# A change to a kernel

A Trainium2 kernel in raw Bass. Each change is traced through the code before it is run; then its result is given, and at the end why.

## The inputs

From the reference program:

~~~python
D_MODEL = 2048
BATCH = 1
SEQ = 256
DEPTH = 1
GRID_W = 64
CTX_LEN = 256
Q_BLOCK = 128
HEAD_DIM = 128
BRANCH_W = 512
N_BRANCHES = 4
MIX_W = N_BRANCHES * BRANCH_W
A_HEADS = 4
A_KV_HEADS = 2
B_HEADS = 4
NA_KH = 8
NA_KW = 16
C_HEADS = 4
C_KV_HEADS = 2
WINDOW = 128
D_HEADS = 4
MLA_KV_RANK = 512
MLA_NOPE = 128
MLA_ROPE = 64
MLA_V = 128
MLA_QK = MLA_NOPE + MLA_ROPE
ROPE_THETA = 10000.0
EPS = 1e-6
IN_SPLITS = (
    A_HEADS * HEAD_DIM, A_KV_HEADS * HEAD_DIM, A_KV_HEADS * HEAD_DIM, BRANCH_W,
    B_HEADS * HEAD_DIM, B_HEADS * HEAD_DIM, B_HEADS * HEAD_DIM, BRANCH_W,
    C_HEADS * HEAD_DIM, C_KV_HEADS * HEAD_DIM, C_KV_HEADS * HEAD_DIM, BRANCH_W,
    D_HEADS * MLA_QK, MLA_KV_RANK, MLA_ROPE, BRANCH_W,
)
IN_COLS = sum(IN_SPLITS)
PLE_DIM = 256
SSM_HEAD_DIM = 64
SSM_INNER = D_MODEL
SSM_HEADS = SSM_INNER // SSM_HEAD_DIM
SSM_GROUPS = 4
SSM_STATE = 128
SSM_CONV = 4
SSM_CHUNK = 128
SSM_HPG = SSM_HEADS // SSM_GROUPS
ATT_HEAD_DIM = 64
FFN_CONV = 3
def setup_inputs(seed=0):
    out = dict(first_inputs(seed))
    for name, value in second_inputs(seed + 1).items():
        if name != "x":
            out[name + "_2"] = value
    return out
def setup_inputs(seed=0):
    import zlib
    import numpy as np
    out = dict(_drawn_inputs(seed))
    spreads = {}
    factors = {'ctx': 3.539,
     'norm_g': 8.0,
     'b_ada': 8.0,
     'a_q_g': 8.0,
     'a_k_g': 8.0,
     'b_q_g': 8.0,
     'b_k_g': 8.0,
     'b_rpb': 8.0,
     'c_q_g': 8.0,
     'c_k_g': 8.0,
     'c_sink': 8.0,
     'd_q_g': 8.0,
     'd_k_g': 8.0,
     'd_kv_g': 8.0,
     'd_w_uk': 6.962,
     'attn_norm_g_2': 3.142,
     'conv_b_2': 28.072,
     'd_skip_2': 200.0,
     'ssm_norm_g_2': 37.776,
     'q_norm_g_2': 67.683,
     'k_norm_g_2': 8.0,
     'sinks_2': 200.0,
     'ffn_norm_g_2': 13.317,
     'ffn_conv_b_2': 13.267,
     'ple_norm_g_2': 200.0,
     'ple_post_g_2': 200.0}
    for name, (base, spread) in spreads.items():
        noise = np.random.default_rng([zlib.crc32(name.encode()), seed]).standard_normal(out[name].shape)
        drawn = base * np.exp(spread * noise) if base else spread * noise
        out[name] = __import__('jax').numpy.asarray(drawn.astype(out[name].dtype))
    for name, factor in factors.items():
        out[name] = (out[name] * factor).astype(out[name].dtype)
    return out
~~~

## The kernel

This version passes the check below. Parts that the changes do not touch are left out, as marked.

~~~python
from contextlib import ExitStack
import numpy as np
import concourse.bass as bass
from concourse import mybir
F32 = mybir.dt.float32
FR = mybir.dt.float32r
I32 = mybir.dt.int32
ALU = mybir.AluOpType
ACT = mybir.ActivationFunctionType
AX = mybir.AxisListType.X
P = 128
D = 2048
NT = 2
# ... lines 14 to 64 left out
        self.eng, self.sem, self.n, self.extra = eng, sem, 0, None
# ... lines 66 to 75 left out
def bcast(ap, *dims):
    return ap.to_broadcast([P, *dims])
def build(nc, a, out):
    ctx = ExitStack()
    with ctx:
        BASE = 16512
        def at(name, off, shape, dt=F32):
            return nc.alloc_sbuf_tensor_at(name, list(shape), dt, offset=BASE + 4 * off)
        def sem(name):
            return ctx.enter_context(nc.semaphore(name))
# ... lines 86 to 99 left out
        GW = [at(f"gate_w{i}", o, [P, 1024]) for i, o in enumerate((40960, 47936))]
        GACC = [at(f"gate_acc{i}", o, [P, W]) for i, o in enumerate((41984, 48960, 22528, 25152))]
# ... lines 102 to 126 left out
        H = at("h", 43008, [P, NT, D])
        GATE = at("gate", 47104, [P, D])
        XN = at("xn", 20480, [P, NT, D])
        JUNK = at("junk", 24576, [P, D])
        Z = at("z", 16384, [P, NT, D])
        Q2 = at("q2", 20480, [P, NT, D])
        KV2 = at("kv2", 24576, [P, NT, 1024])
        XBC = at("xbc", 31744, [P, 24, 256])
        CV = at("conv_tmp", 37888, [P, 2, 4, 256])
        CVE = at("conv_tanh", 39936, [P, 2, 4, 256])
        ZE = at("z_tanh", 41984, [P, NT, W])
        SQ2 = at("sq2", 41984, [P, 1024])
        DTF = at("dt_features", 47104, [P, 256])
        RT2 = at("rope_tmp2", 47104, [P, 4, 64])
        XST = at("xs_t", 12288, [P, NT, D])
# ... lines 142 to 148 stand in the diff
        S2 = at("small2", 49152, [P, 848])
        KC2 = at("const2", 50000, [P, 5 * P])
        FRQ = at("freq", 50640, [P, 8])
        XDEC = at("x_dec", 31744, [P, D])
        PREV = at("prev_t", 33792, [P, D])
        QT2 = at("qt2", 12288, [P, 16, 256])
        KT2 = at("kt2", 31744, [P, 8, 2, 256])
        PR2 = at("probs2", 35840, [P, 2, 512])
        PT2 = at("probs_t2", 36864, [P, 2, 512])
        IDR = at("ident_r", 41984, [P, P], FR)
        MKR = at("swa_mask_r", 42112, [P, 256], FR)
        KDUP = [at(f"k_dup{t}", o, [P, 8, P]) for t, o in enumerate((4096, 7168))]
        JUNK3 = at("junk3", 48128, [P, W])
        AG = at("acc_g", 47104, [P, 4, 256])
        AU = at("acc_u", 48128, [P, 4, 256])
# ... lines 164 to 170 left out
        bank = [ctx.enter_context(nc.psum_tensor(f"bank{i}", [P, 512], F32)) for i in range(8)]
        rpb_dram = nc.dram_tensor("rpb_rows_dram", (64, 4 * 7 * P), F32).ap()
        DTR = ST[:, 480:544].rearrange("p (t h) -> p t h", t=NT)
        DT_V, DT_T, DT_L, DT_E, DT, ADT = (S2[:, o:o + 64].rearrange("p (t h) -> p t h", t=NT)
# ... lines 175 to 181 left out
        DT_EA, CS, DL, NSINK = S2[:, 424:456], S2[:, 648:744], S2[:, 744:776], S2[:, 264:296]
# ... lines 183 to 204 left out
        pt_copied = sem("pt_copied")
        pv_done = sem("pv_done")
        o_done = sem("o_done")
        hd_ready = sem("heads_ready")
        ht = sem("heads_t")
        ht_copied = sem("heads_t_copied")
        se_exp = sem("tanh_ready")
        s_start, s_rows, s_x, s_ctx = sem("start_loads"), sem("row_loads"), sem("x_load"), sem("ctx_load")
        s_ct, s_ctc, s_silc = sem("ct_psum"), sem("ct_copied"), sem("silu_c")
        ada_in = [sem(f"ada_loaded{i}") for i in range(ADA_RING)]
        ada_used, mod_out = sem("ada_used"), sem("mod_rows_out")
        gw_in = [sem(f"gate_w_loaded{i}") for i in range(2)]
        gw_used, s_gc, s_gcols, s_ones = sem("gate_w_used"), sem("gate_cols_psum"), sem("gate_cols"), sem("ones_set")
        s_colp, s_cols, s_modc = sem("cols_psum"), sem("cols_ready"), sem("mod_cols_psum")
        s_rpb, s_rpbz, s_tab, s_bm = (sem("rpb_stored"), sem("rpb_rows_loaded"), sem("tables1"), sem("bias_loaded"))
# ... lines 220 to 226 stand in the diff
        seg_in, seg_ps, seg_e, m_ready = sem("seg_in"), sem("seg_psum"), sem("seg_exp"), sem("m_ready")
        y_mm, y_out = sem("y_products"), sem("y_added")
        cv_ready, cve_ready = sem("conv_ready"), sem("conv_tanh")
        s_ang, s_sin = sem("angles"), sem("sines")
        s_fc, s_fct, s_fcc = sem("ffn_rows"), sem("ffn_cols_psum"), sem("ffn_cols")
        g_ready, e_ready, ff_ready, ff_hi, ff_lo = (sem("ffn_g"), sem("ffn_exp"), sem("ffn_product"),
                                                    sem("ffn_hi"), sem("ffn_lo"))
# ... lines 234 to 240 stand in the diff
        dt_rows, dt_t = sem("dt_rows"), sem("dt_transposed")
        kd_scaled = sem("kd_scaled")
        s_dq = sem("d_query_squares")
        s_mr = sem("swa_mask")
        s_p, s_pg, s_out = sem("p_loaded"), sem("ple_gain"), sem("out_stored")
        block = ctx.enter_context(nc.Block())
        N_IN1, J_IN1 = 0, 8
        N_KV, J_KV = N_IN1 + 15 * 8, J_IN1 + 15
        N_O1, J_O1 = N_KV + 4, J_KV + 2
        N_IN2, J_IN2 = N_O1 + 32, J_O1 + 4
        N_O2, J_O2 = N_IN2 + 16 * 8 + 1, J_IN2 + 17
        N_UP, J_UP = N_O2 + 64, J_O2 + 4
        N_DN, J_DN = N_UP + 22 * 8, J_UP + 22
        N_PP, J_PP = N_DN + 4 * 22, J_DN + 4
        N_PG, J_PG = N_PP + 4, J_PP + 4
# ... lines 256 to 270 left out
        GATE_AT = {n: g for g, n in enumerate(8 * jj + i for jj in (1, 4, 5, 8) for i in range(8))}
# ... lines 272 to 332 left out
                return kd((blk + 2) % 4)[:, j, lo:lo + n]
            if blk < 2:
                return PC[:, blk, PCC[m] + j * P + lo:PCC[m] + j * P + lo + n]
            c = COL[m] + 512 + j * P + lo
            return PX[:, blk - 2, c:c + n]
        def query_rows(m, h, t, lo, n):
            hd = 192 if m == "D" else P
            c = COL[m] + h * hd + lo
            return PX[:, t, c:c + n]
        def head_groups1(m):
            parts = ((0, P, QT, KT), (P, 64, QTR, KTR)) if m == "D" else ((0, P, QT, KT),)
            for lo, n, qt, kt in parts:
                for k in range(2):
                    yield ([query_rows(m, 2 * k + i, t, lo, n) for i in range(2) for t in range(NT)],
                           qt[0:n, 2 * k:2 * k + 2, :])
# ... lines 348 to 354 stand in the diff
        Q_GROUPS = [([Q2[:, t, (2 * k + i) * P:(2 * k + i + 1) * P] for i in range(2) for t in range(NT)],
                     QT2[:, 2 * k:2 * k + 2, :]) for k in range(8)]
        K_GROUPS = [([KDUP[t][:, 2 * k + i, :] for i in range(2) for t in range(NT)], k) for k in range(4)]
        HT1 = {}
        n_ht = 0
        for m in MIX:
# ... lines 361 to 367 stand in the diff
        def norm_rounds(gain, base=0):
            return [([XN[:, t, (2 * r + i) * P:(2 * r + i + 1) * P] for i in range(2) for t in range(NT)],
                     [(256 * i, 256 * i + 256, COLS[:, gain + 2 * r + i:gain + 2 * r + i + 1], None) for i in range(2)],
                     base + 512 * r) for r in range(8)]
        def row_rounds(src, gain, base):
            return [([src[:, t, (2 * r + i) * P:(2 * r + i + 1) * P] for i in range(2) for t in range(NT)],
                     [(256 * i, 256 * i + 256, COLS[:, gain + 2 * r + i:gain + 2 * r + i + 1], None) for i in range(2)]
                     if gain is not None else [(0, 512, None, None)], base + 512 * r)
                    for r in range(src.shape[2] // 256)]
        ROUNDS = {
            R_X: [([H0N[:, t, k * P:(k + 1) * P] for t in range(NT)] + [CX[:, t, k * P:(k + 1) * P] for t in range(NT)],
                   [(256 * w, 256 * w + 256, SB[:, k, w:w + 1], BB[:, k, w:w + 1]) for w in range(2)], 512 * k)
                  for k in range(KD)],
            R_KV: [([PX[:, t, CKV + k * P:CKV + (k + 1) * P] for t in range(NT)]
                    + [PC[:, t, 2048 + k * P:2048 + (k + 1) * P] for t in range(NT)],
# ... lines 383 to 385 left out
            R_O2: row_rounds(Y, 64, 0) + row_rounds(Q2, None, 4096),
# ... lines 387 to 442 left out
        def _(g):
# ... lines 444 to 487 left out
            for o, name in enumerate(("d_q_g", "d_k_g")):
# ... lines 489 to 500 left out
            roots(SSQ["D"], 24, 192)
            g.wait_ge(rstd, 6)
            for tt in range(4):
                col = SSQ["D"] + 8 + 4 * tt
                own(nc.gpsimd.tensor_tensor(kd(tt), kd(tt), ST[:, col:col + 4].rearrange(
                    "p (h d) -> p h d", d=1).to_broadcast([P, 4, 192]), ALU.mult))
                nc.gpsimd.tensor_tensor(kd(tt), kd(tt), G1D[:, 192:384].rearrange(
                    "p (h d) -> p h d", h=1).to_broadcast([P, 4, 192]), ALU.mult).then_inc(kd_scaled, 1)
            g.wait_ge(o_done, 32)
            g.dma_start(H[:, :, :], a["x"][0].rearrange("(t p) n -> p t n", p=P)).then_inc(s_h, 16)
            g.dma_start(KC2[:, :], a["const"][:, K_SWA:K_SWA + 5 * P]).then_inc(s_t5, 16)
            g.dma_start(FRQ[:, :], a["const"][:, K_FREQ:K_FREQ + 8]).then_inc(s_t5, 16)
            for o, name, n in ((0, "dt_bias_2", 32), (32, "a_log_2", 32), (64, "d_skip_2", 32), (96, "sinks_2", 32),
                               (128, "q_norm_g_2", 64), (192, "k_norm_g_2", 64)):
                g.dma_start(S2[:, o:o + n], a[name][0].partition_broadcast(P)).then_inc(s_t5, 16)
            g.dma_start(POS[:, :], a["positions_2"]).then_inc(s_t5, 16)
# ... lines 517 to 543 stand in the diff
                y = Y[:, t, :].rearrange("p (g d) -> p g d", g=4)
                nc.gpsimd.tensor_tensor(y, y, ST[:, 120 + 4 * t:124 + 4 * t].rearrange(
                    "p (h d) -> p h d", d=1).to_broadcast([P, 4, 512]), ALU.mult).then_inc(y_scaled, 1)
            g.wait_ge(pv_done, 32 + 24)
            g.dma_start(FROW[:, 0, :], a["ffn_conv_w_2"][0:128, :]).then_inc(s_fc, 16)
            g.dma_start(FROW[:, 1, :], a["ffn_conv_w_2"][128:256, :]).then_inc(s_fc, 16)
            g.dma_start(FROW[0:8, 2, :], a["ffn_conv_w_2"][256:264, :]).then_inc(s_fc, 16)
            g.dma_start(FROW[8:96, 2, :], a["ffn_conv_b_2"]).then_inc(s_fc, 16)
            roots_h()
            g.wait_ge(ff_ready, 11)
            g.dma_start(PIN[:, :, :], a["p_2"].rearrange("(t p) n -> p t n", p=P)).then_inc(s_p, 16)
            roots_h()
            g.dma_start(PG[:, :], a["ple_post_g_2"][0].partition_broadcast(P)).then_inc(s_pg, 16)
            roots(34, 2, D)
            g.wait_ge(s_pg, 16)
        @block.scalar
        def _(act):
            own = Chain(act, a_own)
            def hi(n, slot, size, count):
# ... lines 563 to 567 left out
                nc.scalar.activation(whi[:, slot, 0:size], raw[:, slot, 0:size], ACT.Copy).then_inc(hi_ready, 1)
# ... lines 569 to 571 left out
            def copy(dst, src):
                return nc.scalar.activation(dst, src, ACT.Copy)
# ... lines 574 to 589 left out
            def one_round(first, k):
                r, (_, pieces, place) = first + k, ROUNDS[first][k]
                act.wait_ge(tr, r + 1)
                if pieces[0][3] is not None and r % 2 == 1:
                    if r >= 2:
                        act.wait_ge(xl_ready, r - 1)
                    for c0, c1, scale, shift in pieces:
                        ins = nc.scalar.activation(TMP[:, 1, c0:c1], round_bank(r)[:, c0:c1], ACT.Identity, scale=scale,
                                                   bias=shift)
                    own(ins)
                    copy(XH[:, place:place + 512], TMP[:, 1, :]).then_inc(xh_ready, 1)
                    return
                for c0, c1, scale, shift in pieces:
                    dst, src = XH[:, place + c0:place + c1], round_bank(r)[:, c0:c1]
                    if scale is None:
                        ins = copy(dst, src)
                    elif shift is None:
                        ins = nc.scalar.activation(dst, src, ACT.Copy, scale=scale)
                    else:
                        ins = nc.scalar.activation(dst, src, ACT.Identity, scale=scale, bias=shift)
# ... lines 610 to 631 left out
            def groups(first, todo):
                for k, (src, dst) in enumerate(todo, first):
# ... lines 634 to 638 left out
                    copy(dst, b).then_inc(ht_copied, 1)
            def prob(u, s_of, width, nh, sink, buf):
# ... lines 641 to 643 left out
                for i in range(nh):
                    ins = nc.scalar.activation(buf[:, u % 2, i * width:(i + 1) * width],
                                               bank[u % 2][:, i * width:(i + 1) * width], ACT.Exp,
                                               bias=NM[:, u % 4, i:i + 1], scale=s_of, accum_out=SM[:, u % 4, i:i + 1])
                if sink:
                    ins = nc.scalar.activation(ES[:, u % 4, 0:nh], MX[:, u % 4, 0:nh], ACT.Exp)
                ins.then_inc(ex_done, 1)
            def copy_pt(u, buf):
# ... lines 652 to 654 left out
                copy(buf[:, u % 2, :], bank[2 + u % 2][:, :]).then_inc(pt_copied, 1)
# ... lines 656 to 670 left out
            nc.scalar.activation(CE[0:32, :], CROW[0:32, :], ACT.Tanh, scale=0.5).then_inc(se_exp, 1)
# ... lines 672 to 679 left out
            for n in range(N_ADA):
                if n % 8 == 7:
# ... lines 682 to 684 left out
                    copy(MOD[:, col:col + W], ada_bank(j)[:, :]).then_inc(evac, 1)
# ... lines 686 to 694 left out
            def out_in1(j):
# ... lines 696 to 700 left out
                for tt in range(nt):
                    dst = PX[:, tt, c:c + w] if tt < NT else PC[:, tt - NT, pc:pc + w]
                    ins = copy(dst, banks_of(j)[tt][:, 0:w])
                ins.then_inc(evac, 1)
            def gate_exp(m, k):
                act.wait_ge(sums, k)
                nc.scalar.activation(SQ[:, :].rearrange("p (t n) -> p t n", t=NT),
                                     PX[:, :, GCOL[m]:GCOL[m] + 512], ACT.Tanh, scale=0.5).then_inc(se_exp, 1)
# ... lines 709 to 714 left out
            def attend1(m):
                groups(HT1[m], head_groups1(m))
                u0 = 8 * MIX.index(m)
                scale = S192 if m == "D" else S128
                prob(u0, scale, 512, 1, m == "C", PR)
                for u in range(u0, u0 + 8):
                    if u + 1 < u0 + 8:
                        prob(u + 1, scale, 512, 1, m == "C", PR)
# ... lines 723 to 733 left out
            def out_kv(j):
                for tt in range(4):
                    b = banks_of(j)[tt]
                    if j == J_KV:
                        ins = copy(kd(tt)[:, :, 0:P], b[:, :].rearrange("p (h d) -> p h d", h=4))
                    else:
                        ins = copy(vd(tt), b[:, :])
# ... lines 741 to 746 left out
            def gate_rows(j):
                if j == J_O1:
                    for k in range(4):
                        act.wait_ge(s_gp, k + 1)
                        copy(GATE[:, k * W:(k + 1) * W], bank[(2, 3, 6, 7)[k]][:, :]).then_inc(s_gt, 1)
            phase(N_O1, N_IN2, gate_rows, job_squares(J_O1, JUNK), R_O1)
            job_squares(J_O1, JUNK)(J_O1 + 3, 3)
            def out_in2(j):
                c, w, kind = JOBS2[j - J_IN2]
                b = banks_of(j)
                if kind == "N":
                    copy(DTF[0:32, :], b[0][0:32, 0:256]).then_inc(dt_rows, 1)
                    return
                if kind == "F":
                    for i in range(4):
                        ins = copy(XBC[:, (c - 2048) // P + i, :], b[i][:, 0:256])
                    ins.then_inc(evac, 1)
                    return
                for t in range(NT):
# ... lines 766 to 769 left out
                    else:
                        dst = KV2[:, t, c - 7200:c - 7200 + w]
                    ins = copy(dst, b[t][:, 0:w])
                ins.then_inc(evac, 1)
            def later_in2(j, back):
                c, w, kind = JOBS2[j - J_IN2]
                if w == 32 and back == 3:
                    act.wait_ge(dt_t, 1)
                    copy(DTR, banks_of(j)[1][:, 0:64].rearrange("p (t h) -> p t h", t=NT)).then_inc(evac, 1)
                if w == 32 and back == 5:
                    act.wait_ge(s_dt_v, 1)
                    own(nc.scalar.activation(DT_E, DT_T, ACT.Exp))
                    nc.scalar.activation(DT_EA, S2[:, 32:64], ACT.Exp)
                    nc.scalar.activation(DT_L, DT_E, ACT.Ln, bias=1.0).then_inc(s_dt_a, 1)
                if w == 32 and back == 6:
                    act.wait_ge(s_ang, 1)
                    nc.scalar.activation(SIN, ANG, ACT.Sin)
                    nc.scalar.activation(COS, ANG2, ACT.Sin).then_inc(s_sin, 1)
                if c < 2048 and back == 3:
                    act.wait_ge(evac, j + 1)
                    if c:
                        act.wait_ge(z_done, c // W)
                    nc.scalar.activation(ZE[:, :, :], Z[:, :, c:c + W], ACT.Tanh, scale=0.5).then_inc(se_exp, 1)
                if kind == "F" and back == 6:
                    q = (c - 2048) // W
                    act.wait_ge(cv_ready, q + 1)
                    nc.scalar.activation(CVE[:, q % 2], CV[:, q % 2], ACT.Tanh, scale=0.5).then_inc(cve_ready, 1)
            phase(N_IN2, N_O2, out_in2, later_in2, R_IN2)
            later_in2(J_O2 - 1, 3)
# ... lines 799 to 804 stand in the diff
                b = bank[k % 2][:, :].rearrange("p (a c) -> p a c", a=2)
# ... lines 806 to 826 stand in the diff
                if 9 <= b < 15:
                    qk_copy(2 * b - 18)
                    qk_copy(2 * b - 17)
            act.wait_ge(y_mm, 16)
            copy(IDR[:, :], ID[:, :])
            copy(MKR[:, 0:256], KC2[:, 0:256]).then_inc(s_mr, 1)
            for t in range(NT):
                for g4 in range(4):
                    act.wait_ge(y_out, 4 * t + g4 + 1)
                    ins = nc.scalar.activation(TMP[:, 0, :], Y[:, t, g4 * W:(g4 + 1) * W], ACT.Square,
                                               accum_out=ST[:, 120 + 4 * t + g4:121 + 4 * t + g4])
                    if t * 4 + g4 < 7:
                        own(ins)
            ins.then_inc(group_sums, 1)
            def prob2(u):
# ... lines 842 to 848 left out
            phase(N_O2, N_UP, lambda j: None, job_squares(J_O2, JUNK), R_O2)
            job_squares(J_O2, JUNK)(J_O2 + 3, 3)
            for n in range(N_UP + 2, N_UP + 16):
# ... lines 852 to 854 left out
                if n == N_UP + 14:
                    act.wait_ge(g_ready, 1)
                    nc.scalar.activation(EG[:, :, :], AG[:, :, :], ACT.Tanh, scale=0.5).then_inc(e_ready, 1)
            with act.Fori(0, 10) as i:
                for k in range(16):
                    n = N_UP + 16 + k
                    hi(i * 16 + n, n % RING, 1024, i * 64 + 16 * (n // RING + 1))
                    if k == 7:
                        act.wait_ge(ff_ready, i + 1)
                        copy(XH[:, bass.ds(i * 1024 + 4096, 1024)].rearrange("p (c t) -> p c t", c=4),
                             EG[:, :, :]).then_inc(ff_hi, 1)
                    if k == 14:
                        act.wait_ge(g_ready, i + 2)
                        act.wait_ge(ff_lo, i + 1)
                        nc.scalar.activation(EG[:, :, :], AG[:, :, :], ACT.Tanh, scale=0.5).then_inc(e_ready, 1)
# ... lines 870 to 872 left out
            copy(XH[:, 14336:15360].rearrange("p (c t) -> p c t", c=4), EG[:, :, :]).then_inc(ff_hi, 1)
# ... lines 874 to 880 left out
            def out_pp(j):
                b = banks_of(j)
                c = (j - J_PP) * W
                for t in range(NT):
                    ins = copy(PE_[:, t, c:c + W], b[t][:, :])
# ... lines 886 to 889 left out
            def out_pg(j):
                if j > J_PG:
                    act.wait_ge(evac, j)
                for t in range(NT):
                    ins = nc.scalar.activation(SG[:, t, :], banks_of(j)[t][:, :], ACT.Tanh, scale=0.5)
# ... lines 895 to 897 left out
        def _(dve):
            own = Chain(dve, v_own)
            tt_, ts_, stt = nc.vector.tensor_tensor, nc.vector.tensor_scalar, nc.vector.scalar_tensor_tensor
            def lo(n, slot, size):
# ... lines 902 to 904 left out
                tt_(wlo[:, slot, 0:size], raw[:, slot, 0:size], whi[:, slot, 0:size].bitcast(F32),
# ... lines 906 to 929 left out
            def one_round(first, k):
                r, (_, pieces, place) = first + k, ROUNDS[first][k]
                dve.wait_ge(xh_ready, r + 1)
                if pieces[0][3] is not None and r % 2 == 0:
                    if r >= 2:
                        dve.wait_ge(xl_ready, r - 1)
                    for c0, c1, scale, shift in pieces:
                        ins = ts_(TMP[:, r % 2, c0:c1], round_bank(r)[:, c0:c1], scale, shift, ALU.mult, ALU.add)
                    own(ins)
                if pieces[0][3] is not None:
                    tt_(XL[:, place:place + 512], TMP[:, r % 2, :], XH[:, place:place + 512].bitcast(F32),
                        ALU.subtract).then_inc(xl_ready, 1)
                    return
                for c0, c1, scale, _ in pieces:
                    lo_, hi_ = XL[:, place + c0:place + c1], XH[:, place + c0:place + c1].bitcast(F32)
                    src = round_bank(r)[:, c0:c1]
                    if scale is None:
                        ins = tt_(lo_, src, hi_, ALU.subtract)
                    else:
                        ins = stt(lo_, src, scale, hi_, ALU.mult, ALU.subtract)
# ... lines 950 to 953 left out
            def heads3(ap, nh):
                return ap.rearrange("p (h d) -> p h d", h=nh)
            def per_head(col, nh, hd):
                return ST[:, col:col + nh].rearrange("p (h d) -> p h d", d=1).to_broadcast([P, nh, hd])
            def over_heads(ap, nh):
                return ap.rearrange("p (h d) -> p h d", h=1).to_broadcast([P, nh, ap.shape[1]])
            def squares(src, col, scratch):
                nh, hd = src.shape[1], src.shape[2]
                q = heads3(scratch[:, 0:nh * hd], nh)
                own(tt_(q, src, src, ALU.mult))
                own(nc.vector.tensor_reduce(ST[:, col:col + nh], q, AX, ALU.add))
            def scale_heads(src, col, gains):
                own(tt_(src, src, per_head(col, src.shape[1], src.shape[2]), ALU.mult))
                h = 0
                for n, gain in gains:
                    ins = tt_(src[:, h:h + n, :], src[:, h:h + n, :], over_heads(gain, n), ALU.mult)
                    h += n
                own(ins)
            def rope(src, cos, sin, tmp):
# ... lines 973 to 975 left out
                v = [heads3(tmp[:, k, 0:nh * n], nh) for k in range(4)]
                tt_(v[0], x1, c, ALU.mult)
                tt_(v[1], x2, s, ALU.mult)
                tt_(v[2], x1, s, ALU.mult)
                own(tt_(v[3], x2, c, ALU.mult))
                tt_(x1, v[0], v[1], ALU.subtract)
                own(tt_(x2, v[2], v[3], ALU.add))
# ... lines 983 to 999 left out
            def mod_columns(i):
# ... lines 1001 to 1003 left out
                def pair(cols):
                    return cols.rearrange("p (k w) -> p k w", w=1).to_broadcast([P, 4, 2])
                own(tt_(sb, b[:, 0], pair(MCOL_B[:, 16 + 4 * i:20 + 4 * i]), ALU.add))
                tt_(bb, b[:, 1], pair(MCOL_B[:, 4 * i:4 * i + 4]), ALU.add)
# ... lines 1008 to 1028 left out
            def gate_columns():
                dve.wait_ge(s_gc, 1)
                own(tt_(GCOLS, bank[7][:, 0:32].rearrange("p (k w) -> p k w", w=2)[:, :, 0], GCOL_B, ALU.add))
# ... lines 1032 to 1034 left out
            def qk_parts(m):
                nk = KVH[m]
                if m == "D":
                    return ([(heads3(PX[:, t, D0:D0 + 768], 4), 4, SSQ[m] + 4 * t, t) for t in range(NT)]
                            + [(kd(tt), 0, SSQ[m] + 8 + 4 * tt, tt if tt < NT else None) for tt in range(4)])
                return ([(heads3(PX[:, t, COL[m]:COL[m] + 512 + nk * P], 4 + nk), 4, SSQ[m] + (4 + nk) * t, t)
                         for t in range(NT)]
                        + [(heads3(PC[:, t, PCC[m]:PCC[m] + nk * P], nk), 0, SSQ[m] + (4 + nk) * NT + nk * t, None)
# ... lines 1043 to 1059 left out
            def negmax(u, nh, width, scale, masked, nsink):
                dve.wait_ge(sc_done, u + 1)
                if masked is not None:
                    cols, mask = masked
                    own(tt_(cols, cols, mask, ALU.add))
                own(nc.vector.tensor_reduce(MX[:, u % 4, 0:nh],
                                            bank[u % 2][:, :].rearrange("p (h k) -> p h k", h=nh), AX, ALU.max))
                if nsink is None:
                    ts_(NM[:, u % 4, 0:nh], MX[:, u % 4, 0:nh], -scale, None, ALU.mult).then_inc(nm_ready, 1)
                    return
                own(stt(NM[:, u % 4, 0:nh], MX[:, u % 4, 0:nh], -scale, nsink, ALU.mult, ALU.min))
                tt_(MX[:, u % 4, 0:nh], NM[:, u % 4, 0:nh], nsink, ALU.subtract).then_inc(nm_ready, 1)
            def denominator(u, nh, sink):
                dve.wait_ge(ex_done, u + 1)
                if sink:
                    own(tt_(SM[:, u % 4, 0:nh], SM[:, u % 4, 0:nh], ES[:, u % 4, 0:nh], ALU.add))
# ... lines 1076 to 1105 left out
            def later_in1(j, back):
# ... lines 1107 to 1131 left out
                if jj == 13:
                    if back == 3:
                        dve.wait_ge(evac, j + 1)
                    if back in (3, 4, 5, 6):
                        squares(heads3(LATENT[back - 3], 1), 36 + back - 3, SQ)
# ... lines 1137 to 1182 left out
            def out_o1(j):
# ... lines 1184 to 1188 left out
                for t in range(NT):
                    ins = tt_(TMP[:, t, :], banks_of(j)[t][:, :], GATE[:, c:c + W], ALU.mult)
                own(ins)
                ins = tt_(H[:, :, c:c + W], H[:, :, c:c + W], TMP[:, :, :], ALU.add)
# ... lines 1193 to 1201 left out
            def dt_part(back):
                if back == 3:
                    dve.wait_ge(s_t5, 9 * 16)
                    dve.wait_ge(evac, J_IN2 + 2)
                    own(tt_(DT_V, DTR, S2[:, 0:32].rearrange("p (a h) -> p a h", a=1).to_broadcast([P, NT, 32]),
                            ALU.add))
                    own(ts_(DT_T, DT_V, -1.0, None, ALU.mult))
                    tt_(DT_T, DT_T, DT_V, ALU.min).then_inc(s_dt_v, 1)
# ... lines 1210 to 1219 left out
                if back == 5:
                    own(ts_(ANG, ANG, 3.1415925, -3.1415925, ALU.min, ALU.max))
                    own(ts_(ANG2, ANG, -1.0, None, ALU.mult))
                    own(tt_(ANG2, ANG2, ANG, ALU.min))
                    ts_(ANG2, ANG2, float(np.pi / 2), None, ALU.add).then_inc(s_ang, 1)
                if back == 7:
                    dve.wait_ge(s_dt_a, 1)
                    own(stt(DT, DT_V, 0.0, DT_L, ALU.max, ALU.add))
                    stt(ADT, DT, -1.0, DT_EA.rearrange("p (a h) -> p a h", a=1).to_broadcast([P, NT, 32]),
                        ALU.mult, ALU.mult).then_inc(s_dt_v, 1)
                    own(ts_(NSINK, S2[:, 96:128], -1.0, None, ALU.mult))
            q3 = [heads3(Q2[:, t, :], 32) for t in range(NT)]
            def qk_part(k, j, back):
                heads = [q3[t][:, 8 * k:8 * k + 8, :] if k < 4 else heads3(KV2[:, t, 0:512], 8) for t in range(NT)]
                gain = S2[:, 128:192] if k < 4 else S2[:, 192:256]
                if back == 3:
                    dve.wait_ge(evac, j + 1)
                    for t in range(NT):
                        ins = tt_(heads3(SQ2[:, W * t:W * t + W], 8), heads[t], heads[t], ALU.mult)
                    own(ins)
                if back == 4:
                    nc.vector.tensor_reduce(ST[:, QK2 + 16 * k:QK2 + 16 * k + 16], heads3(SQ2[:, :], 16), AX,
                                            ALU.add).then_inc(sums, 1)
                if back == 6:
                    dve.wait_ge(rstd, 8 + k)
                    for t in range(NT):
                        ins = tt_(heads[t], heads[t], per_head(QK2 + 16 * k + 8 * t, 8, 64), ALU.mult)
                    own(ins)
                if back == 7:
                    for t in range(NT):
                        ins = tt_(heads[t], heads[t], over_heads(gain, 8), ALU.mult)
                    own(ins)
                if back == 8:
# ... lines 1253 to 1256 left out
                    if k == 4:
                        dve.sem_inc(qk_ready, 1)
            def later_in2(j, back):
                c, w, kind = JOBS2[j - J_IN2]
                if w == 32:
                    dt_part(back)
                if 5152 <= c < 7712:
                    qk_part((c - 5152) // W, j, back)
                if c < 2048 and back == 4:
                    dve.wait_ge(se_exp, 6 + c // W)
                    own(silu_from_tanh(ZE[:, :, :], Z[:, :, c:c + W]))
                    dve.sem_inc(z_done, 1)
                if kind != "F":
                    return
                q = (c - 2048) // W
                if back in (3, 5):
                    i0 = 0 if back == 3 else 2
                    dve.wait_ge(evac, j + 1)
                    for tap in range(4):
                        for i in range(i0, i0 + 2):
                            k = 4 * q + i
                            x, y = XBC[:, k, :], CV[:, q % 2, i, :]
                            wt = COLS[:, 128 + (3 - tap) * 24 + k:129 + (3 - tap) * 24 + k]
                            if tap == 0:
                                ins = ts_(y, x, wt, COLS[:, 80 + k:81 + k], ALU.mult, ALU.add)
                            else:
                                ins = stt(y[:, tap:256], x[:, 0:256 - tap], wt, y[:, tap:256], ALU.mult, ALU.add)
                        if tap < 3:
                            own(ins)
                    if back == 5:
                        ins.then_inc(cv_ready, 1)
                if back == 7:
                    dve.wait_ge(cve_ready, q + 1)
                    e = CVE[:, q % 2]
                    own(stt(e, e, 1.0, CV[:, q % 2], ALU.add, ALU.mult))
                    ins = ts_(XBC[:, 4 * q:4 * q + 4, :], e, 0.5, None, ALU.mult)
                    if q == 5:
                        ins.then_inc(hd_ready, 1)
            phase(N_IN2, N_O2, None, later_in2, R_IN2)
            def b32(ap, n=64):
                return ap.rearrange("p (h d) -> p h d", d=1).to_broadcast([P, ap.shape[1], n])
            dve.wait_ge(s_cs, 1)
            own(nc.vector.tensor_copy(CS, bank[0][:, 0:96]))
            tt_(DL, CS[:, 64:96], CS[:, 0:32], ALU.subtract).then_inc(s_dt_v, 1)
            tri3 = over_heads(KC2[:, 256:384], 4)
            def seg_rows(b):
                t, h0 = b // 8, 4 * (b % 8)
                if b >= 2:
                    dve.wait_ge(seg_ps, b - 1)
                tt_(RR[:, b % 2], tri3, b32(ADT[:, t, h0:h0 + 4], P), ALU.mult).then_inc(seg_in, 1)
            seg_rows(0)
            seg_rows(1)
            for t in range(NT):
# ... lines 1310 to 1316 stand in the diff
            own(x_dt(0))
# ... lines 1318 to 1323 stand in the diff
                yv = Y[:, t, g4 * W:(g4 + 1) * W]
                own(tt_(yv, bank[6 + k % 2][:, :], yv, ALU.add))
                tt_(yv, yv, Z[:, t, g4 * W:(g4 + 1) * W], ALU.mult).then_inc(y_out, 1)
            for b in range(16):
# ... lines 1328 to 1338 stand in the diff
                        dve.wait_ge(y_init, 2)
                    dve.wait_ge(yo_ps, k + 1)
                    own(tt_(heads3(YO[:, :], 8), heads3(bank[k][:, :], 8), b32(E1[:, 8 * k:8 * k + 8]), ALU.mult))
                    own(tt_(Y[:, 1, k * W:(k + 1) * W], Y[:, 1, k * W:(k + 1) * W], YO[:, :], ALU.add))
                    dve.sem_inc(yo_done, 1)
                if b % 2 == 0 and b:
                    add_y(b // 2 - 1)
            add_y(7)
            def scores2(u):
                t, heads = UNITS2[u - 32]
                nh, w = len(heads), 256 if t else P
                negmax(u, nh, w, S64, None, NSINK[:, heads[0]:heads[0] + nh])
            def output2(u):
                t, heads = UNITS2[u - 32]
                nh = len(heads)
                denominator(u, nh, True)
                tt_(q3[t][:, heads[0]:heads[0] + nh, :], heads3(bank[4 + u % 2][:, 0:64 * nh], nh),
                    b32(RS[:, u % 4, 0:nh]), ALU.mult).then_inc(o_done, 1)
# ... lines 1357 to 1364 left out
            def add_h(first):
                def f(j):
                    c = (j - first) * W
                    for t in range(NT):
                        h = H[:, t, c:c + W]
                        ins = tt_(h, banks_of(j)[t][:, :], h, ALU.add)
                    ins.then_inc(evac, 1)
                return f
            phase(N_O2, N_UP, add_h(J_O2), None, R_O2)
# ... lines 1374 to 1404 left out
            def low_product(pair, place):
                dve.wait_ge(ff_hi, pair + 1)
                sl = bass.ds(place, 1024) if not isinstance(place, int) else slice(place, place + 1024)
                tt_(XL[:, sl].rearrange("p (c t) -> p c t", c=4), EG[:, :, :],
# ... lines 1409 to 1464 left out
        def _(pe):
# ... lines 1466 to 1469 left out
            def token_major(b4, nt, t, k0, last, stride, base, width, slot):
                for c in range(t):
# ... lines 1472 to 1474 left out
                    for tt in range(nt):
                        o = base + k * stride + tt * P
                        for i, (x, w) in enumerate(((XL, wh), (XH, wh), (XH, wl))):
# ... lines 1478 to 1480 left out
            def feature_major(b4, t, k0, last, slot):
                for c in range(t):
                    k = k0 + c
                    for f in range(4):
                        o = c * W + f * P
                        for i, (w, x) in enumerate(((whi, XL), (whi, XH), (wlo, XH))):
# ... lines 1487 to 1489 left out
            def narrow(b, slot):
                for k in range(KD):
                    for i, (w, x) in enumerate(((whi, XL), (whi, XH), (wlo, XH))):
# ... lines 1493 to 1501 left out
            def jobs(first, j0, tiles, stride, base=0, kinds=None, nts=None, moving=None, normalized=None):
                n = first
                for jj, job in enumerate(tiles):
# ... lines 1505 to 1509 left out
                    for t in job:
# ... lines 1511 to 1538 left out
                        if n == N_O1 + 8:
                            for k in range(KD):
                                ins = mm(bank[(2, 3, 6, 7)[k // 4]][:, (k % 4) * P:(k % 4 + 1) * P],
                                         GCOLS[:, k:k + 1].to_broadcast([P, P]), ID[:, :], start=True, stop=True)
# ... lines 1543 to 1556 left out
            def one_round(first, k, normalized=None):
# ... lines 1558 to 1562 left out
                for i, src in enumerate(sources):
                    ins = nc.tensor.transpose(round_bank(r)[:, i * P:(i + 1) * P], src, ID[:, :])
                ins.then_inc(tr, 1)
            def groups(first, todo):
                for k, (sources, _) in enumerate(todo, first):
                    if k >= 2:
                        pe.wait_ge(ht_copied, k - 1)
                    for i, src in enumerate(sources):
# ... lines 1571 to 1634 left out
            def attend1(m):
# ... lines 1636 to 1639 left out
                pe.wait_ge(ht_copied, HT1[m] + len(todo))
# ... lines 1641 to 1658 left out
            pe.wait_ge(o_done, 32)
            jobs(N_O1, J_O1, O1_T, 256, moving=R_O1)
            pe.wait_ge(evac, J_IN2)
            jobs(N_IN2, J_IN2, IN2_T, 256, kinds=[j[2] for j in JOBS2], moving=R_IN2, normalized=2)
            TRI, SLT, ONE = KC2[:, 256:384], KC2[:, 384:512], KC2[:, 512:640]
            pe.wait_ge(hd_ready, 5)
            pe.wait_ge(s_dt_v, 2)
            pe.wait_ge(evac, J_O2 - 1)
            for t in range(NT):
                mm(bank[0][:, 32 * t:32 * t + 32], TRI, ADT[:, t, :], start=True, stop=True)
            mm(bank[0][:, 64:96], ONE, ADT[:, 0, :], start=True, stop=True).then_inc(s_cs, 1)
            for t in range(NT):
                for g in range(4):
                    ins = mm(bank[1 + t][:, g * P:(g + 1) * P], XBC[:, 16 + g, t * P:(t + 1) * P],
                             XBC[:, 20 + g, t * P:(t + 1) * P], start=True, stop=True)
# ... lines 1674 to 1683 stand in the diff
                   stop=True).then_inc(seg_ps, 1)
            seg(0)
            seg(1)
            groups(HT_XS, XS_GROUPS)
            pe.wait_ge(cb_ready, 2)
            pe.wait_ge(s_dt_v, 3)
            pe.wait_ge(ht_copied, HT_XS + 9)
            pe.wait_ge(xd_ready, 1)
            for b in range(16):
                t, h0 = b // 8, 4 * (b % 8)
                if b + 2 < 16:
                    seg(b + 2)
                if b == 8:
                    pe.wait_ge(xd_ready, 2)
                pe.wait_ge(m_ready, b + 1)
                if b % 2 == 0 and b >= 4:
                    pe.wait_ge(y_out, b // 2 - 1)
                for i in range(4):
                    c = 64 * ((h0 + i) % 8)
                    ins = mm(bank[6 + (b // 2) % 2][:, c:c + 64], m_ring(b)[:, i, :],
                             XDT[:, t, (h0 + i) * 64:(h0 + i + 1) * 64], start=True, stop=True)
                ins.then_inc(y_mm, 1)
                if b < 4:
                    mm(bank[b][:, :], BT[:, b, :], XDEC[:, b * W:(b + 1) * W], start=True, stop=True).then_inc(st_ps, 1)
                elif b < 8:
                    k = b - 4
                    pe.wait_ge(st_ready, k + 1)
                    mm(bank[k][:, :], XBC[:, 20 + k, P:2 * P], PREV[:, k * W:(k + 1) * W], start=True,
                       stop=True).then_inc(yo_ps, 1)
                elif b < 14:
                    for k in (2 * b - 16, 2 * b - 15):
                        if k == 0:
                            pe.wait_ge(qk_ready, 1)
                            pe.wait_ge(yo_done, 4)
                        if k == 8:
                            pe.wait_ge(kdup_ready, 4)
                        if k >= 2:
                            pe.wait_ge(ht_copied, HT_Q + k - 1)
                        for i, src in enumerate((Q_GROUPS + K_GROUPS)[k][0]):
                            ins = nc.tensor.transpose(bank[k % 2][:, i * P:(i + 1) * P], src, ID[:, :])
                        ins.then_inc(ht, 1)
            pe.wait_ge(ht_copied, HT_K + 4)
            def scores2(u):
# ... lines 1727 to 1729 left out
                for i, h in enumerate(heads):
                    mm(bank[u % 2][:, i * w:(i + 1) * w], IDR[:, :], MKR[:, 256 - w:256], start=True, stop=False)
                    ins = mm(bank[u % 2][:, i * w:(i + 1) * w], QT2[:, h // 2, t * P:(t + 1) * P],
                             KT2[:, h // 4, h % 2, 0:w], start=False, stop=True)
                ins.then_inc(sc_done, 1)
            def values2(u):
# ... lines 1736 to 1739 left out
                for i, h in enumerate(heads):
                    for blk in range(nb):
                        c = (i * nb + blk) * P
                        v = 512 + (h // 4) * 64
                        ins = mm(bank[4 + u % 2][:, i * 64:(i + 1) * 64], PT2[:, u % 2, c:c + P],
                                 KV2[:, blk, v:v + 64], start=blk == 0, stop=blk == nb - 1)
# ... lines 1746 to 1758 left out
            jobs(N_O2, J_O2, O2_T, 256, moving=R_O2)
            pe.wait_ge(s_fc, 64)
            for k, n in enumerate((128, 128, 96)):
# ... lines 1762 to 1805 left out
~~~

## The check

Each version is built for the chip and then run in the instruction-level simulator with its race detector on. The run must end, and the outputs must be finite and agree with the reference within bounds. A version can fail by a data race, a semaphore race, a deadlock, NaN or inf, wrong values, a read of memory that it has not written, or a refusal by the build. The simulator fills memory that was never written with NaN and refuses most reads of bytes that still belong to an earlier tile.

## Change 1, to the kernel above

~~~diff
--- before.py
+++ after.py
@@ -142,7 +142,7 @@
         XDT = at("x_dt", 27648, [P, NT, D])
         CBT = at("cbt", 26624, [P, NT, 4, P])
         Y = at("y", 37888, [P, NT, D])
-        MR01, MR2 = at("m_ring", 41984, [P, 2, 4, P]), at("m_ring2", 8192, [P, 4, P])
+        MR = [at(f"m_ring{i}", o, [P, 4, P]) for i, o in enumerate((8192, 8704, 11264))]
         RR = at("r_ring", 47104, [P, 2, 4, P])
         BT = at("b_t", 48128, [P, 4, P])
         YO = at("y_off", 48640, [P, 512])
@@ -220,7 +220,7 @@
         s_gp, s_gt, s_h = sem("gate_psum"), sem("gate_ready"), sem("h_reloaded")
         s_t5 = sem("tables5")
         s_dt_v, s_dt_a, s_cs = sem("dt_vector"), sem("dt_scalar"), sem("cumsum_psum")
-        y_init, s_kz = sem("y_init"), sem("kt2_zero")
+        y_init = sem("y_init")
         cb_ps, cb_ready = sem("cb_psum"), sem("cb_ready")
         xd_ready, st_ps, st_ready = sem("x_dt_ready"), sem("states_psum"), sem("states_ready")
         yo_ps, yo_done = sem("y_off_psum"), sem("y_off_added")
@@ -234,7 +234,6 @@
         z_done = sem("z_done")
         qk_ready = sem("qk_ready")
         kdup_ready = sem("k_dup_ready")
-        seg_in_g = sem("seg_in_gpsimd")
         y_scaled = sem("y_scaled")
         s_bb = sem("mod_cols_ready")
         s_tabh = sem("tables_heads")
@@ -348,7 +347,7 @@
                 for j in range(KVH[m]):
                     yield [key_rows(m, j, blk, lo, n) for blk in range(4)], kt[0:n, j, :]
         def m_ring(b):
-            return MR01[:, b % 3] if b % 3 < 2 else MR2[:, :, :]
+            return MR[b % 3][:, :, :]
         XS_GROUPS = [([XBC[:, 4 * k + i, t * P:(t + 1) * P] for i in range(4)], XST[:, t, k * 512:(k + 1) * 512])
                      for t in range(NT) for k in range(4)]
         XS_GROUPS.insert(4, ([XBC[:, 16 + i, 0:P] for i in range(4)], BT[:, :, :]))
@@ -361,7 +360,6 @@
             HT1[m] = n_ht
             n_ht += len(list(head_groups1(m)))
         QK2 = 152
-        SEG_DVE = 6
         HT_XS = n_ht
         HT_Q = HT_XS + len(XS_GROUPS)
         HT_K = HT_Q + len(Q_GROUPS)
@@ -517,27 +515,6 @@
             roots_h()
             for k in range(5):
                 roots(QK2 + 16 * k, 16, 64)
-            g.wait_ge(s_t5, 9 * 16)
-            g.wait_ge(z_done, 4)
-            g.wait_ge(qk_ready, 1)
-            for t in range(NT):
-                g.wait_ge(ht_copied, HT_XS + (4 if t == 0 else 9))
-                nc.gpsimd.tensor_tensor(Y[:, t, :].rearrange("p (h d) -> p h d", h=32),
-                                        XST[:, t, :].rearrange("p (h d) -> p h d", h=32),
-                                        S2[:, 64:96].rearrange("p (h d) -> p h d", d=1).to_broadcast([P, 32, 64]),
-                                        ALU.mult).then_inc(y_init, 1)
-            for b in range(SEG_DVE, 16):
-                g.wait_ge(seg_ps, b - 1)
-                nc.gpsimd.tensor_tensor(RR[:, b % 2], KC2[:, 256:384].rearrange("p (h d) -> p h d", h=1).to_broadcast(
-                    [P, 4, P]), ADT[:, b // 8, 4 * (b % 8):4 * (b % 8) + 4].rearrange(
-                        "p (h d) -> p h d", d=1).to_broadcast([P, 4, P]), ALU.mult).then_inc(seg_in_g, 1)
-                if b < SEG_DVE + 4:
-                    t, i = (b - SEG_DVE) // 2, (b - SEG_DVE) % 2
-                    nc.gpsimd.tensor_copy(KDUP[t][:, :, 64 * i:64 * i + 64],
-                                          KV2[:, t, 0:512].rearrange("p (h d) -> p h d", h=8)).then_inc(kdup_ready, 1)
-                if b == 12:
-                    g.wait_ge(yo_ps, 4)
-                    nc.gpsimd.memset(KT2[:, :, :, :], 0.0).then_inc(s_kz, 1)
             roots(120, 8, 512, group_sums)
             g.wait_ge(rstd, 13)
             for t in range(NT):
@@ -799,6 +776,14 @@
             act.wait_ge(s_dt_v, 3)
             nc.scalar.activation(DEC, DL, ACT.Exp)
             nc.scalar.activation(E1, CS[:, 32:64], ACT.Exp).then_inc(s_dt_a, 1)
+            def decay(b):
+                act.wait_ge(seg_ps, b + 1)
+                if b >= 3:
+                    act.wait_ge(y_mm, b - 2)
+                nc.scalar.activation(m_ring(b), bank[4 + b % 2][:, :].rearrange("p (h l) -> p h l", h=4),
+                                     ACT.Exp).then_inc(seg_e, 1)
+            decay(0)
+            decay(1)
             groups(HT_XS, XS_GROUPS)
             def qk_copy(k):
                 act.wait_ge(ht, HT_Q + k + 1)
@@ -806,21 +791,25 @@
                 if k == 0:
                     act.wait_ge(y_init, 2)
                     act.wait_ge(xd_ready, 2)
-                if k == 8:
-                    act.wait_ge(s_kz, 1)
                 if k < 8:
                     copy(Q_GROUPS[k][1], b).then_inc(ht_copied, 1)
                 else:
                     g = k - 8
                     copy(KT2[0:64, 2 * g:2 * g + 2, 0, :], b[0:64])
                     copy(KT2[64:128, 2 * g:2 * g + 2, 1, :], b[64:128]).then_inc(ht_copied, 1)
-            act.wait_ge(z_done, 4)
+            zero = KC2[:, 256:512].rearrange("p (a c) -> p a c", a=1).to_broadcast([P, 8, 256])
+            act.wait_ge(qk_ready, 1)
             for b in range(16):
-                act.wait_ge(seg_ps, b + 1)
-                if b >= 3:
-                    act.wait_ge(y_mm, b - 2)
-                nc.scalar.activation(m_ring(b), bank[4 + b % 2][:, :].rearrange("p (h l) -> p h l", h=4),
-                                     ACT.Exp).then_inc(seg_e, 1)
+                if b >= 2:
+                    decay(b)
+                if 5 <= b <= 8:
+                    t, i = (b - 5) // 2, (b - 5) % 2
+                    copy(KDUP[t][:, :, 64 * i:64 * i + 64],
+                         KV2[:, t, 0:512].rearrange("p (h d) -> p h d", h=8)).then_inc(kdup_ready, 1)
+                if 10 <= b <= 11:
+                    act.wait_ge(yo_ps, 4)
+                    q = 64 * (b - 10)
+                    nc.scalar.activation(KT2[q:q + 64, :, 11 - b, :], zero[q:q + 64], ACT.Copy, scale=0.0)
                 if 1 <= b <= 4:
                     act.wait_ge(st_ps, b)
                     copy(PREV[:, (b - 1) * W:b * W], bank[b - 1][:, :]).then_inc(st_ready, 1)
@@ -1310,7 +1299,6 @@
                 dve.wait_ge(cb_ps, t + 1)
                 tt_(CBT[:, t], bank[1 + t][:, :].rearrange("p (g l) -> p g l", g=4), tri3,
                     ALU.mult).then_inc(cb_ready, 1)
-            later_in2(J_O2 - 1, 4)
             def x_dt(t):
                 dve.wait_ge(ht_copied, HT_XS + (4 if t == 0 else 9))
                 return tt_(heads3(XDT[:, t, :], 32), heads3(XST[:, t, :], 32), b32(DT[:, t, :]), ALU.mult)
@@ -1318,6 +1306,8 @@
             dve.wait_ge(s_dt_a, 2)
             dve.wait_ge(ht_copied, HT_XS + 9)
             tt_(heads3(XDEC[:, :], 32), heads3(XDT[:, 0, :], 32), b32(DEC), ALU.mult).then_inc(xd_ready, 1)
+            def skip(t):
+                tt_(heads3(Y[:, t, :], 32), heads3(XST[:, t, :], 32), b32(S2[:, 64:96]), ALU.mult).then_inc(y_init, 1)
             def add_y(k):
                 t, g4 = k // 4, k % 4
                 dve.wait_ge(y_mm, 2 * k + 2)
@@ -1328,11 +1318,16 @@
                 t, g4 = b // 8, (b % 8) // 2
                 dve.wait_ge(seg_e, b + 1)
                 tt_(m_ring(b), m_ring(b), over_heads(CBT[:, t, g4, :], 4), ALU.mult).then_inc(m_ready, 1)
-                if b + 2 < SEG_DVE:
+                if b + 2 < 16:
                     seg_rows(b + 2)
                 if b == 0:
+                    skip(0)
+                    later_in2(J_O2 - 1, 4)
+                    dve.wait_ge(y_init, 1)
+                if b == 1:
                     x_dt(1).then_inc(xd_ready, 1)
-                    dve.wait_ge(y_init, 1)
+                if b == 3:
+                    skip(1)
                 if 5 <= b <= 8:
                     k = b - 5
                     if k == 0:
@@ -1674,10 +1669,7 @@
                 ins.then_inc(cb_ps, 1)
             pe.wait_ge(evac, J_O2)
             def seg(b):
-                if b < SEG_DVE:
-                    pe.wait_ge(seg_in, b + 1)
-                else:
-                    pe.wait_ge(seg_in_g, b - SEG_DVE + 1)
+                pe.wait_ge(seg_in, b + 1)
                 if b >= 2:
                     pe.wait_ge(seg_e, b - 1)
                 mm(bank[4 + b % 2][:, :], SLT, RR[:, b % 2].rearrange("p h l -> p (h l)"), start=True,
~~~

### Trace

1. Hunks in order.
 - `MR` replaces `MR01`/`MR2`: three [P,4,P] tiles of 512 words at 8192, 8704 and 11264, instead of 41984..43008 plus 8192..8704.
 - `s_kz` and `seg_in_g` go.
 - `m_ring` becomes `MR[b % 3]`.
 - `SEG_DVE` goes.
 - GpSimd loses the Y init, segment rows 6..15, the K duplicates and the KT2 memset, with their waits.
 - ScalarE gains `decay` (0 and 1 before `groups`), the KDUP copies at b=5..8 and the KT2 zeroing at b=10,11. It swaps the `z_done` wait for `qk_ready`.
 - VectorE moves `later_in2(J_O2 - 1, 4)` into b=0 and `x_dt(1)` to b=1, adds `skip(0)` and `skip(1)`, and makes all segment rows.
 - TensorE waits on `seg_in` only.

2. Are 8192..9216 and 11264..11776 free? The weight-ring allocations are left out. RING follows from `i * 64 + 16 * (n // RING + 1)` over 16 tiles per trip: 16/RING*16 = 64, so RING = 4. N_KV=120, N_O1=124, N_IN2=156, N_O2=285. The last IN2 tiles 283 and 284 use slots 3 and 0; prefetched 285 and 286 use slots 1 and 2. `range(N_UP + 2, ...)` after a phase suggests a lead of two tiles. KDUP at 4096 and 7168 matches slots 0 and 3 of a 1024-word ring. By the same layout 8192..9216 is slot 0 and 11264..12288 slot 3 of the next ring. Old `m_ring2` already used slot 0 there. This fits, though the 11264 allocation itself is not printed.

3. Is it too early to write 8192 in `decay(0)`? It waits `seg_ps` 1. TensorE issues `seg(0)` after `pe.wait_ge(evac, J_O2)`, and the Trainium skill's PSUM page states that matmuls start and complete in program order, so the last weight reads are over. The weight writers were awaited by those matmuls. Closed.

4. Ring reuse: `decay(3)` overwrites `MR[0]` after `y_mm` 1, TensorE's read for b=0, which followed VectorE's in-place multiply through `m_ready` 1. `decay(15)` waits `y_mm` 13, which is b=12, the same slot. Correct.

5. ScalarE order: `decay(0)` and `decay(1)` now precede `groups(HT_XS, ...)`. TensorE issues `seg(0)`, `seg(1)`, then groups. Those need `seg_in` 1 and 2, from `seg_rows(0)` and `seg_rows(1)` with no wait. No cycle. Banks 4 and 5 already held segment sums across the groups in the former order, so the groups cannot use them.

6. Steady loop. VectorE at b waits `seg_e` b+1, incs `m_ready`, then `seg_rows(b + 2)` waits `seg_ps` b+1, already met because `decay(b)` waited for it. TensorE `seg(b+2)` waits `seg_in` b+3 and `seg_e` b+1. For b=0: seg_in 3, seg_e 1. For b=6: seg_in 9, seg_e 7, both from trip 6. For b=13: seg_in 16, the last of 16 increments. TensorE then waits `m_ready` b+1, already issued by VectorE. Does `add_y` block? At b=2 it needs `y_mm` 2, from TensorE trip 1. At b=4 TensorE wants `y_out` 1, from VectorE trip 2. Besides `seg_ps` b+1, `decay(b)` needs only `y_mm` b-2. At b=5 VectorE waits `yo_ps` 1, from TensorE trip 4, which needs `st_ready` 1, from ScalarE trip 1. No cycle.

7. RR reuse: `seg_rows(b+2)` writes `RR[b%2]` after `seg(b)` finished. One engine now makes every increment of `seg_in`, in order. No semaphore race.

8. Deferred SiLU. ScalarE wrote ZE in `later_in2(J_O2 - 1, 3)`; VectorE waits `se_exp` 6+3=9, incremented before the segment part. ZE (41984..43008) formerly collided with `m_ring`, hence the removed `z_done` wait. The next printed writer there is IDR/MKR, after `act.wait_ge(y_mm, 16)`, which through `m_ready` 16 follows VectorE's trip 0. First reader of that Z is `add_y`, b=2 at the earliest, after `own(silu_from_tanh(...))`. Closed.

9. `skip(0)` writes Y[:,0] over CV words. VectorE waited `cve_ready` for ScalarE's reads, and its own CV reads are in the `stt` wrapped in `own`, which waits for them. It reads XST after `HT_XS + 9` and S2[64:96] after `s_t5` 9*16 in `dt_part`. The VectorE page warns that a same-engine read after write needs a semaphore: `dve.wait_ge(y_init, 1)` precedes `add_y(0)`, and `dve.wait_ge(y_init, 2)` at b=5 follows `skip(1)` at b=3. Both increments come from VectorE. Closed.

10. `x_dt(1)` at b=1 raises `xd_ready` to 2; XDEC raised it to 1 earlier in the same queue. TensorE wants 2 at b=8. ScalarE's `qk_copy(0)` at b=9 overwrites XST with QT2 after `y_init` 2 and `xd_ready` 2, covering every VectorE read of XST. ScalarE itself copied the XS transposes into it, and VectorE had waited for those copies (`ht_copied` HT_XS + 9) before these increments. Closed.

11. KDUP on ScalarE: b=5,6 give t=0, i=0,1; b=7,8 give t=1, i=0,1. Source KV2[:, t, 0:512] is roped K, ordered by `act.wait_ge(qk_ready, 1)`. Shapes are [P,8,64] on both sides. TensorE waits `kdup_ready` 4 at k=8 (b=12). Could `qk_ready` come late? It is raised inside VectorE's earlier phase, ahead of the segment loop, so no cycle. Closed.

12. KT2 zeroing. b=10: q=0, KT2[0:64,:,1,:]; b=11: q=64, KT2[64:128,:,0,:]. `qk_copy` for k=8..11 fills KT2[0:64,..,0,:] and KT2[64:128,..,1,:], in trips 13 and 14. The four quarters are covered once each, with no overlap. The source is KC2[:,256:512], the TRI and SLT constants; these feed matmuls as finite tables, so scale 0.0 gives zero. Source and destination are [64,8,256], starting at partition 0 or 64 on both sides, and `Copy` with a scale is already used in `one_round`.

13. KT2 (31744..35840) lies over XDEC and PREV. `yo_ps` 4 follows TensorE's last PREV read (trip 7) and XDEC reads (trips 0..3). ScalarE's wait for `yo_ps` 4 in trip 10 needs TensorE trip 7 only, so no hang. TensorE reads KT2 after `ht_copied` reaches HT_K+4, raised by ScalarE copies behind the zero writes; the PSUM page calls ScalarE a strict FIFO. `s_kz` is therefore not missed.

14. Removed GpSimd waits: the next work is `roots(120, 8, 512, group_sums)`. ScalarE raises `group_sums` after `y_out` 8, so GpSimd's scaling of Y stays ordered. `rstd` counts are unchanged, since no roots call was removed. The waits on `seg_in_g` and `s_kz` went with their producers.

15. Weighing: no fault is found. The riskiest access is the third ring tile at 11264, resting on an unprinted ring layout that KDUP's slots support. Next is the KT2 zeroing, closed by `act.wait_ge(yo_ps, 4)`. The forecast is a pass.

Verdict before the run: it passes the check (chance of passing: 86 in 100).

### Result

The version passed the check. It also gave the right result on a Trainium2 chip.

## Why change 1 passed

A near version read memory that it had not written, or went out of bounds:

~~~text
RuntimeError: Attempt to read data for sbuf tensor wlo_51 (id: 8) accessed memory that's potentially conflicting with
  - m_ring_112 (line 83, 
~~~

From that version to this one:

~~~diff
--- before.py
+++ after.py
@@ -143,5 +143,5 @@
         CBT = at("cbt", 26624, [P, NT, 4, P])
         Y = at("y", 37888, [P, NT, D])
-        MR = at("m_ring", 8192, [P, 3, 4, P])
+        MR = [at(f"m_ring{i}", o, [P, 4, P]) for i, o in enumerate((8192, 8704, 11264))]
         RR = at("r_ring", 47104, [P, 2, 4, P])
         BT = at("b_t", 48128, [P, 4, P])
@@ -348,5 +348,5 @@
                     yield [key_rows(m, j, blk, lo, n) for blk in range(4)], kt[0:n, j, :]
         def m_ring(b):
-            return MR[:, b % 3]
+            return MR[b % 3][:, :, :]
         XS_GROUPS = [([XBC[:, 4 * k + i, t * P:(t + 1) * P] for i in range(4)], XST[:, t, k * 512:(k + 1) * 512])
                      for t in range(NT) for k in range(4)]
~~~

The place most likely to break is where the three decay blocks now live. `MR = [at(f"m_ring{i}", ... (8192, 8704, 11264))]` puts 512-word blocks at 8192..9216 and 11264..11776.

The near version's `at("m_ring", 8192, [P, 3, 4, P])` covered 8192..9728, so it differs only in its third block: 9216..9728 instead of 11264..11776. Its message says that a read of `wlo` met bytes potentially conflicting with `m_ring`. That puts a weight-ring tile in the moved block.

The `hi` call in the `Fori` fixes RING at 4. If `wlo` starts at 8192 with 1024-word slots (its allocation is left out, but the message fits), 9216 is slot 1 and 11264 is slot 3. N_O2 is 285 and 285 % 4 = 1, so the likely victim is the first tile of the next job list, loaded ahead. The last two tiles before it, 283 and 284, use slots 3 and 0. Those are free once `pe.wait_ge(evac, J_O2)` has passed, which comes before `seg_ps` and so before `decay(0)`.

The deciding rule comes from the code and the message: scratch laid over a ring may use only slots whose tiles are spent. The other moves hold by their waits: `y_init` 1 and 2, `yo_ps` 4 before KT2 is zeroed, and `seg_in` 1 to 16 from VectorE alone.

The trace in hindsight. The forecast was right. Steps 2 and 3 decided it: RING 4, tiles 283 and 284 in slots 3 and 0, 285 and 286 in slots 1 and 2, recounted and correct. 

Step 2 rested on the left-out ring allocation and on a guessed lead of two tiles. The near version's message supports slot 1 being live, and the pass on simulator and chip supports slots 0 and 3 being free; the exact lead is still not printed. From steps 6, 9, 12 and 13 these points recount correctly: `seg(15)` waits `seg_in` 16, Y[:,0] is 37888..39936 over CV, the four KT2 quarters do not overlap, and KT2 at 31744..35840 covers XDEC and PREV. The result settles step 15's doubt about 11264.

To carry over. When scratch is moved over a weight ring, compute which slots the last spent tiles and the next prefetched tiles occupy modulo the ring size, and check each scratch block against them; a contiguous block can run into a live slot.
